# A change to a kernel

A Trainium2 kernel in Tile. Each change is traced through the code before it is run; then its result is given, and at the end why.

## The inputs

From the reference program:

~~~python
D_MODEL = 2048
BATCH = 1
SEQ = 512
DEPTH = 1
CHUNK = 64
D_RWKV = D_MODEL // 2
D_HGRN = D_MODEL - D_RWKV
RWKV_HEAD = 64
RWKV_HEADS = D_RWKV // RWKV_HEAD
DECAY_RANK = max(32, int(round(1.8 * D_RWKV ** 0.5 / 32)) * 32)
A_RANK = max(32, int(round(1.8 * D_RWKV ** 0.5 / 32)) * 32)
VRES_RANK = max(32, int(round(1.3 * D_RWKV ** 0.5 / 32)) * 32)
HGRN_EXPAND = 128
HGRN_HEADS = D_HGRN // HGRN_EXPAND
HGRN_HEAD_V = D_HGRN // HGRN_HEADS
RWKV_COLS = 4 * D_RWKV + DECAY_RANK + A_RANK
HGRN_COLS = 4 * D_HGRN
IN_COLS = RWKV_COLS + HGRN_COLS
ALPHA = (2 * DEPTH) ** 0.25
BETA = (8 * DEPTH) ** -0.25
LN_EPS = 1e-5
GN_EPS = 64e-5
RMS_EPS = 1e-5
LB_FLOOR = 1e-30
kernel_name = "rwkv7_hgrn2_parallel_deepnorm"
~~~

The reference program's inputs, by name, type and shape:

~~~text
x: float32 [1, 512, 2048]
w_in: float32 [1, 2048, 8320]
shift_mu: float32 [1, 4224]
w_decay0: float32 [1, 1024]
w_decay_up: float32 [1, 64, 1024]
a0: float32 [1, 1024]
a_up: float32 [1, 64, 1024]
k_k: float32 [1, 1024]
k_a: float32 [1, 1024]
r_k: float32 [1, 1024]
ln_x_w: float32 [1, 1024]
ln_x_b: float32 [1, 1024]
v_mix0: float32 [0, 1024]
v_mix_down: float32 [0, 1024, 32]
v_mix_up: float32 [0, 32, 1024]
lb_logits: float32 [1, 1024]
g_norm_w: float32 [1, 1024]
w_out: float32 [1, 2048, 2048]
ln_w: float32 [1, 2048]
ln_b: float32 [1, 2048]
~~~

## The kernel

This version passes the check below. Parts that the changes do not touch are left out, as marked.

~~~python
import math
import concourse.bass as bass
import concourse.tile as tile
from concourse import mybir
from concourse._compat import with_exitstack
F32 = mybir.dt.float32
F32R = mybir.dt.float32r
U8 = mybir.dt.uint8
AF = mybir.ActivationFunctionType
ALU = mybir.AluOpType
AX = mybir.AxisListType
PSUM = bass.MemoryType.PSUM
P = 128
T = 512
D = 2048
KT = D // P
DR = 1024
NPAIR = 8
NHEAD = 8
C = 64
NCH = T // C
LEVELS = (1, 2, 4, 8, 16)
DECAY = math.exp(-0.5)
ALPHA = 2.0 ** 0.25
LN_EPS = 1e-5
GN_EPS = 64e-5
RMS_EPS = 1e-5
HALF = 1024
PC_MU, PC_W0, PC_A0, PC_KK, PC_KA, PC_RK, PC_GW, PC_GB, PC_LB, PC_HW, NPC = (
    0, 33, 41, 49, 57, 65, 73, 81, 89, 97, 105)
def _order():
    o = [("w", 0)]
    for g in range(NPAIR // 2):
        for p in (2 * g, 2 * g + 1):
            o += [("k", p), ("r", p), ("v", p)]
            if g:
                o.append(("z", p - 2))
        o += [("q", 2 * g), ("f", 2 * g), ("g", 2 * g), ("i", g)]
        o += [("q", 2 * g + 1), ("f", 2 * g + 1), ("g", 2 * g + 1)]
    return o + [("z", NPAIR - 2), ("z", NPAIR - 1)]
SETS = {AF.Sigmoid: ("sigmoid",), AF.Tanh: ("exp", "sigmoid"), AF.Exp: ("exp",)}
class Plan:
    AFTER = {"pe": 0.2, "act": 0.145, "dve": 0.13, "pool": 0.06, "dma": 0.0, None: 0.1}
    TO_PE = 0.12
    LEAD = -0.35
    SLACK = 0.6
    EARLY = 0.5
    def __init__(self, room):
        self.clock = {"pe": 0.0, "dve": 0.0, "act": 0.0, "pool": 0.0, "dma": 0.0}
        self.table = None
        self.queues = []
        self.ready, self.busy = {}, {}
        self.room = room
        self.slots = {tag: [(0, 0.0)] * n for tag, n in room.items()}
        self.count, self.used = 0, {}
    def start(self, e, op):
        t = 0.0
        for r in op.reads:
            t = max(t, self.seen(r, e))
        for w in op.writes:
            x, by = self.busy.get(w, (0.0, e))
            if e != "pe" or by is None:
                t = max(t, x if by == e else x + self.AFTER[by])
        return t
    def seen(self, name, e):
        x, by = self.ready.get(name, (-1.0, None))
        if by == e == "pe":
            return x
        return x + self.AFTER[by] + (self.TO_PE if e == "pe" else 0.0)
    def best(self, op):
        c = []
        for e, cost, f in op.ways:
            if op.table and self.table not in op.table:
                cost += 1.3
            r = self.start(e, op)
            s = max(r, self.clock[e])
            c.append((s + cost, s, r, e, f))
        return min(c, key=lambda x: x[0])
    def issue(self, op, way=None):
        end, s, r, e, f = way or self.best(op)
        f()
        if op.table and self.table not in op.table:
            self.table = op.table[0]
        self.clock[e] = end
# ... lines 85 to 93 left out
    def fetched(self, tile, size):
        self.clock["dma"] = max(self.clock["dma"], self.clock["pe"]) + size * 128 / 360e3
        self.ready[tile.tensor.name] = (self.clock["dma"] + 2.0, "dma")
    def queue(self):
        self.queues.append([])
        return self.queues[-1]
    def add(self, queue, gen):
        queue.append([gen, None, False])
    def free(self, tag, n=1):
        return len(self.slots[tag]) >= n
    def step(self, th):
        now = self.clock["pe"]
        gen, item, held = th
        if not held:
            item = next(gen, StopIteration)
            if item is StopIteration:
                th[0] = None
                return True
            th[1:] = item, True
        if callable(item):
            if not item():
                return False
        else:
            way = self.best(item)
            end, s, r, e, f = way
# ... lines 119 to 124 left out
        th[2] = False
        return True
    def pump(self):
        moved = False
        for q in self.queues:
            while q and self.step(q[0]):
                moved = True
                if q[0][0] is None:
                    q.pop(0)
        return moved
    def until(self, test):
        idle = 0
        while not test():
            if self.pump():
                idle = 0
            else:
                self.clock["pe"] += 0.05
                idle += 1
                if idle > 4000:
                    raise RuntimeError("no thread can go on")
    def run(self, gen):
        for item in gen:
            if callable(item):
                self.until(item)
            else:
                self.issue(item)
class Op:
    def __init__(self, ways, reads, writes, table=None):
        def key(ap):
            return getattr(ap, "tensor", ap).name
        self.ways, self.table = ways, table
        self.reads, self.writes = [key(a) for a in reads], [key(a) for a in writes]
@with_exitstack
def mixer_kernel(ctx, tc, x_t, x_r, w_all, par, up, ln_wb, consts, hmask, out):
    nc = tc.nc
    pe, sc_e, dve, pool = nc.tensor, nc.scalar, nc.vector, nc.gpsimd
    cpool = ctx.enter_context(tc.tile_pool(name="cpool", bufs=1))
    spool = ctx.enter_context(tc.tile_pool(name="spool", bufs=1))
    ppool = ctx.enter_context(tc.tile_pool(name="ppool", bufs=1, space=PSUM))
    dpool = ctx.enter_context(tc.tile_pool(name="dpool", bufs=1, space=bass.MemoryType.DRAM))
    ctx.enter_context(tc.manual_schedule())
    uid = [0]
    def nm(s):
        uid[0] += 1
        return f"{s}{uid[0]}"
    PBUFS = {"main": 4, "acc": 2, "mix": 2}
    BUFS = {"t": 16, "q4": 6, "big": 1, "inv": 2, "ia": 1, "g": 4, "wr": 2, "wh": 3, "wl": 3, "pf": 1,
            "pc": 4, "up": 1, "uph": 1, "mv": 4, "rs": 8, "scan": 2, "sm": 2, "ksq": 2, "tot": 2}
    plan = Plan({**BUFS, **PBUFS})
    tags = {}
    def st(tag, shape, dt=F32):
        return spool.tile(shape, dt, tag=tag, name=nm(tag), bufs=BUFS[tag])
    def take(tag, shape=(P, T), dt=F32):
        if not plan.free(tag):
            raise RuntimeError(f"no room: {tag}")
        slot = min(plan.slots[tag])
        plan.slots[tag].remove(slot)
        if tag in PBUFS:
            t = ppool.tile(list(shape), dt, tag=tag, name=nm(tag), bufs=PBUFS[tag])
        else:
            t = st(tag, list(shape), dt)
        name = t.tensor.name
        plan.busy[name] = (slot[1], None)
        tags[name] = tag
        return t
    def drop(*tiles):
        for t in tiles:
            name = t.tensor.name
            plan.slots[tags.pop(name)].append((plan.used.get(name, plan.count), plan.busy[name][0]))
    def room(**need):
        return lambda: all(plan.free(tag, n) for tag, n in need.items())
    def has(S, *names):
        return lambda: all(n in S for n in names)
    def landed(*tiles):
        names = [getattr(t, "tensor", t).name for t in tiles]
        def test():
            now = plan.clock["pe"] + plan.LEAD
            if not plan.free("mix") or min(plan.slots["mix"])[1] + 0.15 > now:
                return False
            return all(n in plan.ready and plan.seen(n, "pe") <= now for n in names)
        return test
    def size(ap):
        n = 1
        for s in ap.shape[1:]:
            n *= s
        return n
    def mm(o, l, r, start=True, stop=True, **kw):
        n = max(size(l), size(r), 32) / (600.0 if size(l) > 64 else 900.0)
        return Op([("pe", n / 4 if r.dtype == F32R else n,
                    lambda: pe.matmul(o, l, r, start=start, stop=stop, **kw))], [l, r], [o])
    def tr(o, i):
        return Op([("pe", 0.11, lambda: pe.transpose(o, i, ident))], [i], [o])
    def act_way(o, i, f, scale=1.0, bias=0.0):
        cost = 0.1 + size(o) * 0.00083
        if f == AF.Copy:
            return "act", cost, lambda: sc_e.activation(o, i, f, scale=scale)
        return "act", cost, lambda: sc_e.activation(o, i, f, scale=scale, bias=bias)
    def act(o, i, f, scale=1.0, bias=0.0):
        return Op([act_way(o, i, f, scale, bias)], [i], [o], SETS.get(f))
    def dve_op(reads, o, f, n=None, per=0.00105):
        return Op([("dve", 0.08 + (n or size(o)) * per, f)], reads, [o])
    def tt(o, a, b, f=ALU.mult):
        return dve_op([a, b], o, lambda: dve.tensor_tensor(o, a, b, f))
    def ts(o, a, s1, s2, f1, f2=None):
        if f2 is None:
            return dve_op([a], o, lambda: dve.tensor_scalar(o, a, s1, None, f1), per=0.0008)
        return dve_op([a], o, lambda: dve.tensor_scalar(o, a, s1, s2, f1, f2), per=0.0008)
    def stt(o, a, s, b, f1, f2):
        return dve_op([a, b], o, lambda: dve.scalar_tensor_tensor(o, a, s, b, f1, f2))
    def red(o, i):
        return dve_op([i], o, lambda: dve.tensor_reduce(o, i, AX.X, ALU.add), size(i))
    def cpred(o, m, i):
        return dve_op([i], o, lambda: dve.copy_predicated(o, m, i))
    def dtr(o, i):
        return dve_op([i], o, lambda: dve.transpose(o, i))
    def dve_tt_way(o, a, b, f=ALU.mult):
        return "dve", 0.08 + size(o) * 0.00105, lambda: dve.tensor_tensor(o, a, b, f)
    def pool_tt_way(o, a, b, f=ALU.mult):
        return "pool", 0.1 + size(o) * 0.0022, lambda: pool.tensor_tensor(o, a, b, f)
    def pool_tt(o, a, b, f):
        return Op([pool_tt_way(o, a, b, f)], [a, b], [o])
    def rsqrt(o, i):
        return Op([("pool", 0.2 + size(o) * 0.166,
                    lambda: pool.tensor_tensor(o, i, mhalf[:, : size(o)], ALU.pow))], [i], [o])
    def memset(o, v):
        return Op([("pool", 0.1, lambda: pool.memset(o, v))], [], [o])
    def copy(o, i, scale=1.0):
        if scale != 1.0:
            f = lambda: dve.tensor_scalar(o, i, scale, None, ALU.mult)
        else:
            f = lambda: dve.tensor_copy(o, i)
        return Op([act_way(o, i, AF.Copy, scale), ("dve", 0.08 + size(o) * 0.00105, f)], [i], [o])
    splits = plan.queue()
    evacs = plan.queue()
    def split(hi, lo, raw):
        yield act(hi, raw, AF.Copy)
        yield tt(lo, raw, hi.bitcast(F32), ALU.subtract)
    def wide(tag):
        return spool.tile([P, T], F32R, tag=tag, name=nm(tag), bufs=KT)
# ... lines 264 to 266 left out
    QT = HALF // 2
    def load(j):
        if j < nload:
            raws[j] = st("wr", [P, HALF])
            nc.sync.dma_start(raws[j], w_all[j])
            plan.fetched(raws[j], 4 * HALF)
    def ready(i, tags=("wh", "wl")):
        if i < 2 * nload and i not in parts:
            parts[i] = tuple(st(t, [P, QT], F32R) for t in tags)
            def run():
                yield from split(*parts[i], raws[i // 2][:, i % 2 * QT : i % 2 * QT + QT])
                if i % 2:
                    load(i // 2 + 2)
            plan.add(splits, run())
    def three(ps, lh, ll, rh, rl, first, last):
        n = size(rh)
        for i, (l, r) in enumerate(((lh, rh), (lh, rl), (ll, rh))):
            plan.clock["pe"] += n / 2370.0
            pe.matmul(ps, l, r, start=first and i == 0, stop=last and i == 2)
            plan.pump()
        if last:
            plan.ready[ps.tensor.name] = plan.busy[ps.tensor.name] = (plan.clock["pe"], "pe")
    def by_now(t):
        n = t.tensor.name
        return n in plan.ready and plan.seen(n, "pe") <= plan.clock["pe"] + plan.LEAD
    def part(i, width):
        ready(i)
        hi, lo = parts[i]
        plan.until(lambda: by_now(lo))
        return (hi.rearrange("p (k c) -> p k c", c=width), lo.rearrange("p (k c) -> p k c", c=width))
    def main_ps(tags=("main",)):
        def test():
            now = plan.clock["pe"]
            return [t for t in tags if plan.free(t) and min(plan.slots[t])[1] + 0.15 <= now]
        plan.until(test)
        return take(min(test(), key=lambda t: min(plan.slots[t])[1]))
    def proj(u, hook=None):
        ps = main_ps()
# ... lines 305 to 316 left out
    def rows(q, width, lh, ll, fin, order=range(KT), hook=None, tags=("main",), early=None):
        pss = []
        per = QT // width
        for j in range(KT // per):
# ... lines 321 to 323 left out
            for t in range(4):
                if j == 0:
                    pss.append(main_ps(tags)[:, :width])
                if early:
                    for i in early[j][t - 1 : t]:
                        ready(q + i, ("t", "t") if i in IN_T else ("wh", "wl"))
                elif 0 < t < 3:
                    ready(q + j + t)
# ... lines 332 to 339 left out
    def unit(n=1):
        u = nunit[0]
        nunit[0] += n
        return u
    cst = cpool.tile([P, 4 * P + T + 32], F32, tag="cst", name="cst")
# ... lines 345 to 350 left out
    ones_r = cpool.tile([P, P], F32R, tag="ones_r", name="ones_r")
    hm = cpool.tile([P, 16 * len(LEVELS)], U8, tag="hm", name="hm")
    pr = cpool.tile([P, NPC], F32, tag="pr", name="pr")
    om = cpool.tile([P, 33], F32, tag="om", name="om")
    half = cpool.tile([P, 8, 8], F32, tag="half", name="half")
    mhalf = cpool.tile([P, 8], F32, tag="mhalf", name="mhalf")
    lw = cpool.tile([P, 6, 8], F32, tag="lw", name="lw")
    olb, lbm = lw[:, 4], lw[:, 5]
    HW0, HA0, HKA, HRK, HGW, HGB, HHW, HOKA = range(8)
    def hcol(i, p):
        return half[:, i, p : p + 1]
    def pcol(base, p):
        return pr[:, base + p : base + p + 1]
    def constants():
        raw = st("ksq", [P, T])[:, : 16 * len(LEVELS)]
        for t, a in ((pr, par), (cst, consts), (raw, hmask)):
            nc.sync.dma_start(t, a)
            plan.fetched(t, 4 * size(t))
        yield ts(om, pr[:, PC_MU : PC_MU + 33], -1.0, 1.0, ALU.mult, ALU.add)
        for i, c in enumerate((PC_W0, PC_A0, PC_KA, PC_RK, PC_GW, PC_GB, PC_HW)):
            yield ts(half[:, i], pr[:, c : c + 8], 0.5, None, ALU.mult)
        yield ts(half[:, HOKA], half[:, HKA], -1.0, 1.0, ALU.mult, ALU.add)
        yield memset(mhalf, -0.5)
        yield dve_op([raw], hm, lambda: dve.tensor_copy(hm, raw))
        yield act(ones_r, ones_blk, AF.Copy)
    def lower_bounds():
        l = pr[:, PC_LB : PC_LB + 8]
        yield tt(lw[:, 0], l, l, ALU.max)
        yield tt(lw[:, 1], l, lw[:, 0], ALU.subtract)
        yield act(lw[:, 1], lw[:, 1], AF.Exp)
        yield dve_op([lw], lw, lambda: dve.reciprocal(lw[:, 2], lw[:, 1]), 8)
        yield tt(lw[:, 2], lw[:, 2], lw[:, 1])
        yield tt(lw[:, 3], lw[:, 2], lw[:, 2], ALU.subtract)
        yield ts(lw[:, 4], lw[:, 3], -1.0, 1.0, ALU.mult, ALU.add)
        yield ts(lw[:, 5], lw[:, 3], 1e-30, None, ALU.max)
    def chunks(t):
        return t.rearrange("p (c s) -> p c s", s=C)
    RESERVE = 4
    def evac_room(n=1):
        return lambda: plan.free("t", n + RESERVE)
    def shift(ps, col, put):
        def run():
            yield evac_room()
            t = take("t")
            yield act(t, ps, AF.Identity, scale=om[:, col : col + 1])
            yield stt(t[:, 1:], ps[:, : T - 1], pcol(PC_MU, col), t[:, 1:], ALU.mult, ALU.add)
            drop(ps)
            put(t)
        plan.add(evacs, run())
    gated = [None] * KT
    SPILL = (0, 1, 2, 3, 4, 5, 8, 9, 10, 11, 12, 13)
    spill = dpool.tile([len(SPILL), P, T], F32, tag="spill", name="spill")
    def put_gated(k, g):
        gated[k] = g
        if k in SPILL:
            def run():
                yield lambda: by_now(g)
                nc.sync.dma_start(spill[SPILL.index(k)], g)
                drop(g)
            plan.add(stores, run())
    scores = {}
    ups = []
    def next_up():
        if len(ups) < NPAIR:
            upw = take("up", [P, 2, P])
            nc.sync.dma_start(upw, up[len(ups)])
            plan.fetched(upw, 8 * P)
            ups.append(upw)
    hc = [slice(64 * h, 64 * h + 64) for h in range(2)]
    def rwkv_prep(S, p):
        if p == 0:
            next_up()
        yield room(t=3, q4=2, uph=1, pf=1, rs=1, ksq=1)
        upw = ups[p]
        ar = take("q4", [P, NCH, 2 * C])
        bk = take("q4", [P, NCH, 2 * C])
        a, sg, kx2 = take("t"), take("t"), take("t")
        uph = take("uph", [P, 2, P], F32R)
        yield act(uph, upw, AF.Copy)
        for i, own in enumerate((slice(64, 128), slice(0, 64))):
            yield tt(uph[own, i], upw[own, i], uph[own, i].bitcast(F32), ALU.subtract)
        drop(upw)
        yield has(W, "wa")
        for i, (o, xs, own, h) in enumerate(((sg, wah, slice(0, 64), HW0), (a, aah, slice(64, 128), HA0))):
            yield landed(uph, xs, wal)
            if i == 0:
                next_up()
            ps = take("mix")
            yield mm(ps, uph[:, i], xs, stop=False)
            yield mm(ps, uph[own, i], wal[own], start=False)
            yield act(o, ps, AF.Tanh, scale=0.5, bias=hcol(h, p))
            drop(ps)
        drop(uph)
        yield Op([act_way(sg, sg, AF.Identity, bias=1.0),
                  ("dve", 0.08 + T * 0.0008, lambda: dve.tensor_scalar(sg, sg, 1.0, None, ALU.add))], [sg], [sg])
        yield Op([("dve", 1.15, lambda: dve.tensor_tensor_scan(sg, reset, sg, 0.0, ALU.mult, ALU.add))],
                 [sg], [sg])
        pf = take("pf", [P, NCH, C + 1])
        yield memset(pf[:, :, 0:1], 1.0)
        yield has(S, "k")
        k = S["k"]
        yield act(kx2, k, AF.Identity, scale=pcol(PC_KK, p))
        yield landed(kx2)
        pss = take("mix")
        for j in range(4):
            yield tr(pss[:, j * P : j * P + P], kx2[:, j * P : j * P + P])
        sq = take("ksq")
        yield act(sq, pss, AF.Square)
        drop(pss)
        rs = take("rs", [P, 8])
        yield red(rs, sq.rearrange("p (i f) -> p i f", f=64))
        yield ts(rs, rs, 1e-24, None, ALU.max)
        yield rsqrt(rs, rs)
        rn = sq
        yield act(pf[:, :, 1:], chunks(sg), AF.Exp, scale=-DECAY / 2)
        yield act(sg, sg, AF.Exp, scale=DECAY / 2)
        pinv = sg
        S["pc"] = pc = take("pc", [P, NCH])
        yield copy(pc, pf[:, :, C])
        yield copy(rn.rearrange("p (i f) -> p i f", f=64), rs[:, :, None].to_broadcast([P, 8, 64]))
        yield landed(rn)
        psn = take("mix")
        for j in range(4):
            yield tr(psn[:, j * P : j * P + P], rn[:, j * P : j * P + P])
        kap = kx2
        yield tt(kap, kap, psn)
        drop(psn, rs, sq)
        yield tt(ar[:, :, :C], chunks(kap), pf[:, :, :C])
        yield stt(kap, a, 1.0, kap, ALU.add, ALU.mult)
        yield stt(bk[:, :, :C], chunks(kap), 0.5, chunks(pinv), ALU.mult, ALU.mult)
        yield ts(a, a, hcol(HKA, p), hcol(HOKA, p), ALU.mult, ALU.add)
        yield tt(k, k, a)
        yield tt(bk[:, :, C:], chunks(k), chunks(pinv))
        drop(a, kap, pinv)
        o = S["ot"] = take("t")
        S["o"] = o.rearrange("p (j f) -> p j f", f=P)
        yield has(S, "r")
        r = S["r"]
        yield tt(ar[:, :, C:], chunks(r), pf[:, :, 1:])
        drop(pf)
        yield stt(r, r, hcol(HRK, p), k, ALU.mult, ALU.mult)
        drop(k)
        S["ar"], S["bk"] = ar, bk
        odd = p % 2
        if odd == 0:
            yield room(big=1)
            scores[p // 2] = take("big", [P, 32, P])
        sc = scores[p // 2]
        for c4 in range(0, NCH, 4):
            yield landed(bk, ar)
            yield room(mix=2)
            pss = [take("mix") for h in range(2)]
            for c in range(c4, c4 + 4):
                for h in range(2):
                    yield mm(pss[h][:, (c - c4) * P : (c - c4 + 1) * P], bk[hc[h], c], ar[hc[h], c])
            for h in range(2):
                i0 = odd * 16 + h * NCH + c4
                yield tt(sc[:, i0 : i0 + 4], pss[h].rearrange("p (i f) -> p i f", f=P),
                         mask_r[:, None, :].to_broadcast([P, 4, P]))
                drop(pss[h])
        S["scored"] = True
        yield has(S, "v")
        yield room(ksq=2)
        rh, rl = (take("ksq", [P, T], F32R) for _ in range(2))
        yield from split(rh, rl, r)
        yield landed(rh, rl, S["v"])
        psb = take("mix")
        yield mm(psb, ones_r, rh, stop=False)
        yield mm(psb, ones_r, rl, start=False)
        drop(rh, rl)
        yield tt(r, psb, S["v"])
        drop(psb)
        S["bv"] = r
    def rwkv_invert(sc):
        yield room(inv=2)
        a_i = take("inv", [64, 32, 32])
        tmp = take("inv", [64, HALF])
        for q in range(2):
            qs = slice(32 * q, 32 * q + 32)
            yield dtr(a_i[qs], sc[qs, :, qs].rearrange("p i t -> p t i"))
        yield memset(a_i.rearrange("p t s -> p (t s)")[:, ::33], 1.0)
        for i in range(1, 31):
            n = 31 - i
            w = tmp[:, : n * i].rearrange("p (t c) -> p t c", c=i)
            yield tt(w, a_i[:, i + 1 :, i, None].to_broadcast([64, n, i]),
                     a_i[:, i, None, :i].to_broadcast([64, n, i]))
            yield tt(a_i[:, i + 1 :, :i], a_i[:, i + 1 :, :i], w, ALU.add)
        t11 = tmp[0:32].rearrange("p (s i) -> p s i", i=32)
        yield dtr(t11, a_i[0:32].rearrange("p t s -> p s t"))
        for q in (1, 0):
            qs = slice(32 * q, 32 * q + 32)
            yield dtr(sc[qs, :, qs].rearrange("p i t -> p t i"), a_i[qs])
        drop(a_i)
        yt = tmp[32:64].rearrange("p (i f) -> p i f", f=32)
        for i0 in (0, 16):
            yield landed(sc, tmp)
            pt = take("mix")
            py = pt.rearrange("p (i f) -> p i f", f=32)
            for i in range(i0, i0 + 16):
                yield mm(py[32:64, i - i0], sc[0:32, i, 32:64], t11[:, :, i])
            yield copy(yt[:, i0 : i0 + 16], py[32:64])
            drop(pt)
        for i0 in (0, 16):
            yield landed(sc, tmp)
            pt = take("mix")
            px = pt.rearrange("p (i f) -> p i f", f=32)
            for i in range(i0, i0 + 16):
                q = 64 * (i % 2)
                yield mm(px[q : q + 32, i - i0], yt[:, i], sc[32:64, i, 32:64])
            for q in range(2):
                yield copy(sc[0:32, i0 + q : i0 + 16 : 2, 32:64], px[64 * q : 64 * q + 32, q::2])
            drop(pt)
        drop(tmp)
    def rwkv_scan(S, half, sc):
        yield has(S, "v")
        yield room(scan=1)
        pc, ar, bk, v = S["pc"], S["ar"], S["bk"], S["v"]
        o_all = S["o"]
        own = take("scan", [P, 8, P])
        zs, bts, bds, rt = [own[:, i] for i in range(3)], [own[:, 3], own[:, 4]], [own[:, 5], own[:, 6]], own[0:64, 7]
        zt = {}
        def turn(c):
            if c % 2 == 0:
                yield landed(v)
                pv = take("mix")
                yield tr(pv[:, :P], v[:, c * C : (c + 2) * C])
                for j in range(2):
                    zt[c + j] = zs[(c + j) % 3]
                    yield copy(zt[c + j][64:128], pv[64 * j : 64 * j + 64, :P])
                drop(pv)
            yield landed(bk)
            pb = take("mix")
            yield tr(pb[:, :P], bk[:, c])
            yield copy(bts[c % 2], pb[:, :P])
            drop(pb)
        yield from turn(0)
        bd = None
        for c in range(NCH):
            inst = [half * 16 + h * NCH + c for h in range(2)]
            z, bt = zt[c], bts[c % 2]
            yield lambda: plan.free("acc")
            px = take("acc")
            if c > 0:
                yield mm(px[:, :P], ar[:, c], bd)
            for h in range(2):
                yield mm(px[0:64, hc[h]], sc[64:128, inst[h], 0:64], z[64:128, hc[h]],
                         start=(c == 0), skip_group_check=True)
            yield copy(rt, px[0:64, :P], scale=-1.0)
            if c < NCH - 1:
                bn = bds[c % 2]
                if c == 0:
                    yield memset(bds[0], 0.0)
                    yield memset(bds[1], 0.0)
                else:
                    yield act(bn, bd, AF.Copy, scale=pc[:, c : c + 1])
                yield from turn(c + 1)
            yield landed(rt)
            psa = take("mix")
            for h in range(2):
                yield mm(psa[hc[h], 0:64], sc[0:64, inst[h], 0:64], rt[:, hc[h]])
            for h in range(2):
                yield copy(z[0:64, hc[h]], psa[hc[h], 0:64])
            drop(psa)
            if c < NCH - 1:
                yield landed(z, bt)
                pd = take("mix")
                for h in range(2):
                    yield mm(pd[hc[h], hc[h]], bt[:, hc[h]], z[:, hc[h]])
            for h in range(2):
                yield mm(px[64:128, hc[h]], sc[:, inst[h], 64:128], z[:, hc[h]],
                         start=(c == 0), skip_group_check=True)
            if c < NCH - 1:
                for h in range(2):
                    yield stt(bn[hc[h], hc[h]], pd[hc[h], hc[h]], pc[hc[h], c : c + 1],
                              bn[hc[h], hc[h]], ALU.mult, ALU.add)
                drop(pd)
                bd = bn
            yield copy(o_all[64 * (c % 2) : 64 * (c % 2) + 64, c // 2], px[64:128, :P])
            drop(px)
        drop(ar, bk, own, pc, v)
    def rwkv_finish(S, p):
        o_all = S["o"]
        yield room(sm=1, ksq=1)
        og = o_all.rearrange("p j (h i) -> p (j h) i", i=64)
        sm = take("sm", [P, 3, 8])
        sq = take("ksq", [P, 8, 64])
        yield red(sm[:, 0], og)
        yield ts(sm[:, 0], sm[:, 0], 1.0 / 64, None, ALU.mult)
        yield tt(og, og, sm[:, 0, :, None].to_broadcast([P, 8, 64]), ALU.subtract)
        yield act(sq, og, AF.Square)
        yield red(sm[:, 1], sq)
        yield ts(sm[:, 1], sm[:, 1], 1.0 / 64, GN_EPS, ALU.mult, ALU.add)
        yield rsqrt(sm[:, 2], sm[:, 1])
        yield tt(og, og, sm[:, 2, :, None].to_broadcast([P, 8, 64]))
        drop(sm, sq)
        yield has(S, "z", "bv")
        yield room(g=1, ksq=1)
        g = take("g")
        sz = take("ksq")
        z = S["z"]
        yield landed(o_all)
        po = take("mix")
        for j in range(4):
            yield tr(po[:, j * P : j * P + P], o_all[:, j])
        yield act(sz, z, AF.Tanh, scale=0.5)
        yield stt(g, po, hcol(HGW, p), S["bv"], ALU.mult, ALU.add)
        drop(po)
        yield stt(z, sz, 1.0, z, ALU.add, ALU.mult)
        yield stt(g, g, hcol(HGB, p), z, ALU.add, ALU.mult)
        drop(z, S["bv"], S["ot"], sz)
        put_gated(p, g)
    def rwkv_group(SS, grp):
        yield lambda: all("scored" in S for S in SS)
        sc = scores[grp]
        yield from rwkv_invert(sc)
        done = []
        def run(S, half):
            yield from rwkv_scan(S, half, sc)
            done.append(half)
            if len(done) == 2:
                drop(sc)
            plan.add(finishes, rwkv_finish(S, 2 * grp + half))
        for half in range(2):
            plan.add(scans[half], run(SS[half], half))
    def tiles(t):
        return t.rearrange("p (c t) -> p c t", t=P)
    def hgrn_head(S, h):
        yield has(S, "f", "q")
        yield room(t=1, q4=2, tot=2)
        q, f, k = S["q"], S["f"], S["k"]
        dt_ = take("t")
        dg = tiles(dt_)
        of = take("q4", [P, 6, P])
        qq = take("q4", [P, 16, 48])
        tots = [take("tot", [P, 256]) for _ in range(2)]
        yield memset(dt_, 0.0)
        yield copy(qq[:, :, :32], q.rearrange("p (b t) -> p b t", t=32))
        yield tt(q, q, f)
        yield copy(qq[:, :, 32:], q.rearrange("p (b j two) -> p b j two", b=16, two=2)[:, :, :, 1])
        near = of[:, 0].rearrange("p (c t) -> p c t", t=32)
        def blocks32(ps, n, moving):
            for b in range(16):
                c, g = b // 4, slice(b % 4 * 32, b % 4 * 32 + 32)
                yield mm(ps[g, c * n : c * n + n], k[:, b * 32 : b * 32 + 32], moving(b))
        def merge(m, w, scores):
            yield cpred(near.rearrange("p c (b two w) -> p c b two w", two=2, w=w)[:, :, :, 1],
                        hm[:, m * 16 : m * 16 + 16].rearrange("p (b w) -> p b w", w=w)[
                            :, None].to_broadcast([P, 4, 16 // w, w]),
                        scores.rearrange("p c (b w) -> p c b w", w=w))
        yield landed(k, qq)
        ps = take("mix")
        yield from blocks32(ps, 48, lambda b: qq[:, b])
        scores = ps[:, :192].rearrange("p (c t) -> p c t", t=48)
        yield tt(near, scores[:, :, :32], eye32[:, None, :].to_broadcast([P, 4, 32]))
        yield from merge(0, 1, scores[:, :, 32:])
        drop(ps, qq)
        tot = f
        for m, w in enumerate((2, 4, 8, 16, 32, 64, 128)):
            hw = w // 2
            nb = T // w
            qv = q.rearrange("p (b two w) -> p b two w", two=2, w=hw)
            kv = k.rearrange("p (b two w) -> p b two w", two=2, w=hw)
            tv = tot[:, : T // hw].rearrange("p (b two) -> p b two", two=2)
            yield tt(qv[:, :, 1], qv[:, :, 1], tv[:, :, 0:1].to_broadcast([P, nb, hw]))
            yield tt(kv[:, :, 0], kv[:, :, 0], tv[:, :, 1:2].to_broadcast([P, nb, hw]))
            nt = tots[m % 2]
            yield tt(nt[:, :nb], tv[:, :, 0], tv[:, :, 1])
            tot = nt
            if w == 128:
                break
            yield landed(q, k)
            ps = take("mix")
            if w < 32:
                yield from blocks32(ps, 16, lambda b: q[:, b * 32 : b * 32 + 32].rearrange(
                    "p (b two w) -> p b two w", two=2, w=w)[:, :, 1])
                yield from merge(m + 1, w, ps[:, :64].rearrange("p (c t) -> p c t", t=16))
                if w == 16:
                    for g in range(4):
                        gs = slice(g * 32, g * 32 + 32)
                        yield copy(dg[gs, :, gs], near[gs])
            else:
                n = P // (2 * w)
                for b in range(4 * n):
                    c, o = b // n, b * 2 * w
                    g = b % 2 * 64
                    at = (b // 2 if w == 64 else c) * w
                    yield mm(ps[g : g + w, at : at + w], k[:, o : o + w], q[:, o + w : o + 2 * w])
                for g in range(2):
                    part = ps[64 * g : 64 * g + w]
                    if w == 64:
                        yield copy(dg[:64, g::2, 64:], part[:, :P].rearrange("p (c t) -> p c t", t=w))
                    else:
                        yield copy(dg[64 * g : 64 * g + 32, :, 64 * g + 32 : 64 * g + 64],
                                   part[:, :P].rearrange("p (c t) -> p c t", t=w))
            drop(ps)
        kt, state = of[:, 0:3], of[:, 3:6]
        yield landed(k)
        ps = take("mix")
        for t in range(3):
            yield tr(ps[:, t * P : t * P + P], k[:, t * P : t * P + P])
        yield copy(kt, tiles(ps)[:, 0:3])
        drop(ps, k)
        yield has(S, "i")
        yield room(g=1, rs=1)
        i_all = S["i"]
        hs = slice(h % 2 * P, h % 2 * P + P)
        yield landed(i_all, of)
        ps = take("mix")
        for t in range(3):
            yield mm(ps[:, t * P : t * P + P], kt[:, t], i_all[:, t, hs])
        yield copy(state[:, 0], ps[:, :P])
        for t in (1, 2):
            yield stt(state[:, t], state[:, t - 1], tot[:, t : t + 1], ps[:, t * P : t * P + P], ALU.mult, ALU.add)
        drop(ps, f, *tots)
        yield landed(dg, of, q)
        po = take("mix")
        for t in range(4):
            o = po[:, t * P : t * P + P]
            yield mm(o, dg[:, t], i_all[:, t, hs], stop=(t == 0))
            if t:
                yield mm(o, q[:, t * P : t * P + P], state[:, t - 1], start=False)
        o2, g = q, take("g")
        yield act(o2, po, AF.Square)
        rs = take("rs", [P, 8])[:, :4]
        yield red(rs, tiles(o2))
        yield ts(rs, rs, 1.0 / P, 4.0 * RMS_EPS, ALU.mult, ALU.add)
        yield rsqrt(rs, rs)
        yield tt(tiles(o2), tiles(po), rs[:, :, None].to_broadcast([P, 4, P]))
        drop(po, of, dt_, rs)
        S["used"]()
        yield landed(o2)
        pn = take("mix")
        for j in range(4):
            yield tr(pn[:, j * P : j * P + P], o2[:, j * P : j * P + P])
        yield has(S, "g")
        yield stt(g, pn, hcol(HHW, h), S["g"], ALU.mult, ALU.mult)
        drop(S["g"], pn, o2)
        put_gated(8 + h, g)
    def silu2(ps, put):
        def run():
            yield evac_room()
            t = take("t")
            yield act(t, ps, AF.Tanh, scale=0.5)
            yield stt(t, t, 1.0, ps, ALU.add, ALU.mult)
            drop(ps)
            put(t)
        plan.add(evacs, run())
    def gates(ps, h, put):
        def run():
            yield evac_room(2)
            f, k = take("t"), take("t")
            yield act(f, ps, AF.Sigmoid)
            yield act(k, ps, AF.Sigmoid, scale=-1.0)
            drop(ps)
            yield ts(f, f, olb[:, h : h + 1], lbm[:, h : h + 1], ALU.mult, ALU.add)
            yield ts(k, k, olb[:, h : h + 1], None, ALU.mult)
            put(f, k)
        plan.add(evacs, run())
# ... lines 809 to 811 left out
    u0, u1 = unit(), unit()
    zero, warm = take("q4", [P, P]), take("mix", [P, P])
    WARM, T0 = 9, 4.0
    dve.memset(zero, 0.0)
# ... lines 816 to 820 left out
    def first(q, tag):
        if q >= 4:
            raw = take("g")
        elif q % 2 == 0:
            raws[q // 2] = st("wr", [P, HALF])
            raw = raws[q // 2][:, :QT]
        else:
            raw = raws[q // 2][:, QT:]
        src = w_all[q // 2, :, q % 2 * QT : q % 2 * QT + QT]
        def bring(c0, c1):
            nc.sync.dma_start(raw[:, c0:c1], src[:, c0:c1])
            plan.fetched(raw, 4 * (c1 - c0))
            def run():
                if q not in parts:
                    parts[q] = tuple(st(t, [P, QT], F32R) for t in ((tag, tag) if tag else ("wh", "wl")))
                hi, lo = parts[q]
                yield from split(hi[:, c0:c1], lo[:, c0:c1], raw[:, c0:c1])
                if c1 < QT:
                    return
                if q >= 4:
                    drop(raw)
                elif q % 2:
                    load(2 * u1 + 2 + q // 2)
            return run
        return bring
    def token(k):
        raw = take("t")
        nc.sync.dma_start(raw, x_t[:, k])
        plan.fetched(raw, 4 * T)
        def run():
            yield from split(xh[k], xl[k], raw)
            drop(raw)
        return run
    plan.clock["dma"] = 0.7
    arrive = []
    def fetch(k):
        a = []
        if k % 4 == 0:
            w0, w1 = first(4 * u0 + k // 4, None), first(4 * u1 + k // 4, "q4")
        if k == 0:
            a = [w0(0, P), token(k), w1(0, P), w0(P, QT), w1(P, QT)]
        elif k % 4 == 0:
            a = [w0(0, QT), token(k), w1(0, QT)]
        else:
            a = [token(k)]
        arrive.append(a)
# ... lines 867 to 870 left out
    for k in range(KT):
# ... lines 872 to 882 left out
        qs = (4 * u0 + k // 4, 4 * u1 + k // 4)
        plan.until(lambda: by_now(xl[k]) and all(q in parts and by_now(parts[q][1]) for q in qs))
        for ps, q in zip((ps0, ps1), qs):
            hi, lo = (a.rearrange("p (k c) -> p k c", c=P) for a in parts[q])
            three(ps, hi[:, k % 4], lo[:, k % 4], xh[k], xl[k], k == 0, k == KT - 1)
    wah, aah, wal = (cpool.tile([P, T], F32R, tag=n, name=n) for n in ("wah", "aah", "wal"))
    W = {}
    def put_wa(t):
        def run():
# ... lines 892 to 895 left out
            yield act(wah, f, AF.Copy)
            yield tt(wal[lo], f[lo], wah[lo].bitcast(F32), ALU.subtract)
            yield copy(t[lo], t[hi])
            yield act(aah, t, AF.Copy)
            yield tt(wal[hi], t[hi], aah[hi].bitcast(F32), ALU.subtract)
            drop(t, f)
            W["wa"] = True
            yield from lower_bounds()
        plan.add(evacs, run())
    shift(ps0, 32, put_wa)
# ... lines 906 to 908 left out
    def reload(n):
        while len(asked) < min(n, KT):
            k = korder[len(asked)]
            asked.append(k)
            if k in SPILL:
                plan.until(lambda: gated[k] is not None and plan.free("t", 1))
                gated[k] = take("t")
                nc.sync.dma_start(gated[k], spill[SPILL.index(k)])
                plan.fetched(gated[k], 4 * T)
    def split_gated(n):
        while len(whole) < min(n, KT):
            k = korder[len(whole)]
            reload(len(whole) + 5)
            plan.until(lambda: gated[k] is not None)
            gh[k], gl[k] = wide("xh"), wide("xl")
            plan.run(split(gh[k], gl[k], gated[k]))
            drop(gated[k])
            whole.append(k)
    def begin_out(j):
        reload(4)
        if j:
            split_gated(j)
    col0 = {"r": 0, "k": 8, "v": 16, "z": 24}
    SS = [{} for p in range(NPAIR)]
    HS = [{} for _ in range(NHEAD)]
    for name, j in _order()[1:]:
        if name == "i":
            ia = []
            def used(ia=ia):
                ia.append(None)
                if len(ia) == 3:
                    drop(ia[0])
            def fin(t, ps, ia=ia, j=j, used=used):
                def run():
                    if t == 0:
                        yield room(ia=1)
                        ia.append(take("ia", [P, 4, 2 * P]))
                    yield copy(ia[0][:, t], ps)
                    drop(ps)
                    if t == 3:
                        for S in HS[2 * j : 2 * j + 2]:
                            S.update(i=ia[0], used=used)
                plan.add(evacs, run())
# ... lines 952 to 959 left out
        if (name, j) == ("k", 0):
            ps = ps1
        else:
            ps = proj(unit(), begin_out if (name, j) == ("z", NPAIR - 1) else None)
        if name in col0:
            shift(ps, col0[name] + j, lambda t, S=SS[j], n=name: S.__setitem__(n, t))
        elif name == "f":
            gates(ps, j, lambda f, k, S=HS[j]: S.update(f=f, k=k))
        else:
            silu2(ps, lambda t, S=HS[j], n=name: S.__setitem__(n, t))
    sums, earlies, norms = plan.queue(), plan.queue(), plan.queue()
    stats = cpool.tile([P, 4, 5, 6], F32, tag="stats", name="stats")
# ... lines 972 to 974 left out
    POOL_COLS = (768, 640, 512, 512)
    blocks = [(0, 512), (512, 512), (1024, 512), (1536, 256), (1792, 256)]
    def keyed(op, reads, writes):
        op.reads, op.writes = reads, writes
        return op
    def cuts(c0, c1):
        return [(max(c0, d * T), min(c1, d * T + T)) for d in range(4) if max(c0, d * T) < min(c1, d * T + T)]
    def y_keys(t, c0, c1):
        return [f"y{t}_{c}" for c in range(c0 // 64, c1 // 64)]
    def premultiply(t, c0, c1):
        c0 = max(c0, POOL_COLS[t])
        if c0 < c1:
            y, w = ys[t][c0 // T][:, c0 % T : (c1 - 1) % T + 1], lnw[0][:, 0, c0:c1]
            k = y_keys(t, c0, c1)
            yield keyed(Op([dve_tt_way(y, y, w), pool_tt_way(y, y, w)], [], []), k, k)
    def finish(t):
# ... lines 991 to 996 left out
        def columns(c0, c1):
            y = ys[t][c0 // T][:, c0 % T : (c1 - 1) % T + 1]
            return y, lnw[0][:, 0, c0:c1], lnw[0][:, 1, c0:c1], out[t * P : t * P + P, c0:c1], y_keys(t, c0, c1)
        def early():
            yield keyed(pool_tt(mv[:, 3:4], mv[:, 2:3], rs, ALU.mult), k_n + k_r, k_m)
            for c0, c1 in cuts(0, POOL_COLS[t]):
                y, w, b, o, k = columns(c0, c1)
                n = c1 - c0
                yield keyed(Op([("act", 0.28 + n * 0.00083, lambda: sc_e.activation(
                    y, y, AF.Identity, scale=rs, bias=mv[:, 3:4]))], [], []), k + k_r + k_m, k)
                yield keyed(pool_tt(y, y, w, ALU.mult), k, k)
                yield keyed(pool_tt(y, y, b, ALU.add), k, k)
                nc.sync.dma_start(o, y)
        def late():
            cols = [columns(*c) for c in cuts(POOL_COLS[t], D)]
            yield from premultiply(t, *last_cols)
            for i in range(len(cols) + 1):
                if i < len(cols):
                    y, w, b, o, k = cols[i]
                    yield keyed(stt(y, w, mv[:, 2:3], y, ALU.mult, ALU.add), k + k_n, k)
                if i:
                    y, w, b, o, k = cols[i - 1]
                    yield keyed(stt(y, y, rs, b, ALU.mult, ALU.add), k + k_r, k)
                    nc.scalar.dma_start(o, y)
        plan.add(earlies, early())
        plan.add(norms, late())
    last_cols = (blocks[4][0], D)
    def row_out(t, b, ps, xr, last=True):
        c0, n = blocks[b]
        d, o = c0 // T, c0 % T
# ... lines 1027 to 1030 left out
        def run():
            yield keyed(stt(y, xr[:, o : o + n], ALPHA, ps, ALU.mult, ALU.add),
                        [xr.tensor.name, ps.tensor.name], k + [y.tensor.name])
            drop(ps)
            if last:
                drop(xr)
            plan.add(sums, rest())
            if b == 4:
                plan.add(sums, finish(t))
        def rest():
            yield keyed(Op([("dve", 0.07 + n * 0.00105, lambda: dve.bn_stats(stats[:, t, b], y))], [], []),
                        k, [f"stat{t}"])
            if b < 4:
                yield from premultiply(t, c0, c0 + n)
        plan.add(evacs, run())
    def residual(t, c0, n):
        xr = take("g")
        nc.sync.dma_start(xr, x_r[t, :, c0 : c0 + n])
        plan.fetched(xr, 4 * n)
        return xr
    xrs = {}
    def fin(t, ps, b):
        c0, n = blocks[b]
        if b == 0 and t == 0:
            for i in range(8):
                y2 = take("q4" if i < 6 else "inv", [P, 2, T])
                yt.extend((y2[:, 0], y2[:, 1]))
        row_out(t, b, ps, xrs[t], n == T)
    def ahead(j, b):
# ... lines 1060 to 1066 left out
        c0, n = blocks[b]
        t = j - (KT // 2 if n == T else 0) - 3
        if 0 <= t < 4:
            plan.until(room(g=1))
            xrs[t] = residual(t, c0, T)
    IN_T = (3, 4, 8, 9, 10, 11, 12, 13)
    early = ((2, 3, 4), (5,), (6,), (7, 8), (9, 10), (11, 12), (13, 14), (15,))
    for b in range(4):
        w = blocks[b][1]
        rows(4 * unit(w // P), w, gh, gl, lambda t, ps, b=b: fin(t, ps, b), korder, lambda j, b=b: ahead(j, b),
             ("main", "acc", "mix") if b else ("main",), early if b == 3 else None)
    last = 4 * unit(2)
    for t in range(4):
        sl = slice(t * P, t * P + P)
        ps = main_ps(("main", "acc", "mix"))[:, :256]
        for n, k in enumerate(korder):
            hi, lo = part(last + n // 2, 256)
            three(ps, gh[k][:, sl], gl[k][:, sl], hi[:, n % 2], lo[:, n % 2], n == 0, n == KT - 1)
        row_out(t, 4, ps, xrs[t])
    plan.until(lambda: not any(plan.queues))
def _layout(inputs):
    import numpy as np
# ... lines 1089 to 1095 left out
    def cols(m, c0, n, per):
        a = m[:, c0 : c0 + n].reshape(KT // per, per, P, n).transpose(0, 2, 1, 3)
        units.append(a.reshape(KT // per, P, per * n))
    first = {"w": 4 * DR, "r": 0, "k": DR, "v": 2 * DR, "z": 3 * DR,
             "q": hg, "f": hg + DR, "i": hg + 2 * DR, "g": hg + 3 * DR}
    for name, j in _order():
        n = 2 * P if name == "i" else P
        cols(w, first[name] + j * n, n, HALF // n)
    k_order = list(range(6)) + list(range(8, 14)) + [14, 6, 15, 7]
# ... lines 1105 to 1110 left out
    def ch(a):
        return a.reshape(-1, P).T
# ... lines 1113 to 1125 left out
    reset = np.tile(np.arange(T) % C != 0, (P, 1))
# ... lines 1127 to 1135 left out
def kernel(**inputs):
    import numpy as np
    import concourse.bacc as bacc
    from concourse.bass_utils import run_bass_kernel_spmd
    arrays = _layout(inputs)
    nc = bacc.Bacc("TRN2", target_bir_lowering=False, num_devices=1)
    args = [
        nc.dram_tensor(n, a.shape, mybir.dt.from_np(a.dtype), kind="ExternalInput").ap()
        for n, a in arrays.items()
    ]
    out = nc.dram_tensor("out", (T, D), F32, kind="ExternalOutput").ap()
# ... lines 1147 to 1151 left out
~~~

## The check

Each version is built for the chip and then run in the instruction-level simulator with its race detector on. The run must end, and the outputs must be finite and agree with the reference within bounds. A version can fail by a data race, a semaphore race, a deadlock, NaN or inf, wrong values, a read of memory that it has not written, or a refusal by the build. The simulator fills memory that was never written with NaN and refuses most reads of bytes that still belong to an earlier tile. Tile gives a tile its slot at its first write; tiles of one tag take their slots in the order in which the code first writes them, while other ready work may be reordered; a deadlock over slots is found when the kernel is built.

## Change 1, to the kernel above

~~~diff
--- before.py
+++ after.py
@@ -568,58 +568,80 @@
         o_all = S["o"]
         own = take("scan", [P, 8, P])
         zs, bts, bds, rt = [own[:, i] for i in range(3)], [own[:, 3], own[:, 4]], [own[:, 5], own[:, 6]], own[0:64, 7]
-        zt = {}
+        inst = [[half * 16 + h * NCH + c for h in range(2)] for c in range(NCH)]
+        bank = {}
         def turn(c):
+            pb = bank[c] = take("mix")
+            yield tr(pb[:, :P], bk[:, c])
             if c % 2 == 0:
-                yield landed(v)
-                pv = take("mix")
-                yield tr(pv[:, :P], v[:, c * C : (c + 2) * C])
+                yield tr(pb[:, P : 2 * P], v[:, c * C : (c + 2) * C])
+        def turned(c):
+            pb = bank.pop(c)
+            if c % 2 == 0:
                 for j in range(2):
-                    zt[c + j] = zs[(c + j) % 3]
-                    yield copy(zt[c + j][64:128], pv[64 * j : 64 * j + 64, :P])
-                drop(pv)
-            yield landed(bk)
-            pb = take("mix")
-            yield tr(pb[:, :P], bk[:, c])
+                    yield copy(zs[(c + j) % 3][64:128], pb[64 * j : 64 * j + 64, P : 2 * P])
             yield copy(bts[c % 2], pb[:, :P])
             drop(pb)
+        def from_v(c, ps, o):
+            for h in range(2):
+                yield mm(ps[hc[h], o : o + 64], sc[64:128, inst[c][h], 0:64], zs[c % 3][64:128, hc[h]])
+        yield landed(bk, v)
         yield from turn(0)
+        yield from turned(0)
+        yield landed(own)
+        ps = take("mix")
+        yield from from_v(0, ps, 0)
+        for h in range(2):
+            yield copy(zs[0][0:64, hc[h]], ps[hc[h], 0:64])
+        drop(ps)
         bd = None
         for c in range(NCH):
-            inst = [half * 16 + h * NCH + c for h in range(2)]
-            z, bt = zt[c], bts[c % 2]
+            more = c < NCH - 1
+            z, bt = zs[c % 3], bts[c % 2]
             yield lambda: plan.free("acc")
             px = take("acc")
             if c > 0:
                 yield mm(px[:, :P], ar[:, c], bd)
-            for h in range(2):
-                yield mm(px[0:64, hc[h]], sc[64:128, inst[h], 0:64], z[64:128, hc[h]],
-                         start=(c == 0), skip_group_check=True)
-            yield copy(rt, px[0:64, :P], scale=-1.0)
-            if c < NCH - 1:
+            if more and landed(bk, v)():
+                yield from turn(c + 1)
+            if c > 0:
+                yield stt(rt, px[0:64, :P], -1.0, z[0:64], ALU.mult, ALU.subtract)
+            else:
+                yield copy(rt, z[0:64], scale=-1.0)
+            if more:
                 bn = bds[c % 2]
                 if c == 0:
                     yield memset(bds[0], 0.0)
                     yield memset(bds[1], 0.0)
                 else:
                     yield act(bn, bd, AF.Copy, scale=pc[:, c : c + 1])
-                yield from turn(c + 1)
-            yield landed(rt)
+                if c + 1 not in bank:
+                    yield landed(bk, v)
+                    yield from turn(c + 1)
+                yield from turned(c + 1)
+            yield landed(own)
             psa = take("mix")
+            at = (64, 0) if c % 3 == 2 else (0, 64)
             for h in range(2):
-                yield mm(psa[hc[h], 0:64], sc[0:64, inst[h], 0:64], rt[:, hc[h]])
-            for h in range(2):
-                yield copy(z[0:64, hc[h]], psa[hc[h], 0:64])
+                yield mm(psa[hc[h], at[0] : at[0] + 64], sc[0:64, inst[c][h], 0:64], rt[:, hc[h]])
+            if more:
+                yield from from_v(c + 1, psa, at[1])
+                to = own[0:64, 0:3:2] if c % 3 == 2 else own[0:64, c % 3 : c % 3 + 2]
+                for h in range(2):
+                    yield copy(to[:, :, hc[h]], psa[hc[h], :P].rearrange("p (i v) -> p i v", v=64))
+            else:
+                for h in range(2):
+                    yield copy(z[0:64, hc[h]], psa[hc[h], at[0] : at[0] + 64])
             drop(psa)
-            if c < NCH - 1:
-                yield landed(z, bt)
+            if more:
+                yield landed(own)
                 pd = take("mix")
                 for h in range(2):
                     yield mm(pd[hc[h], hc[h]], bt[:, hc[h]], z[:, hc[h]])
             for h in range(2):
-                yield mm(px[64:128, hc[h]], sc[:, inst[h], 64:128], z[:, hc[h]],
+                yield mm(px[64:128, hc[h]], sc[:, inst[c][h], 64:128], z[:, hc[h]],
                          start=(c == 0), skip_group_check=True)
-            if c < NCH - 1:
+            if more:
                 for h in range(2):
                     yield stt(bn[hc[h], hc[h]], pd[hc[h], hc[h]], pc[hc[h], c : c + 1],
                               bn[hc[h], hc[h]], ALU.mult, ALU.add)
~~~

### Trace

1. The diff is one hunk in `rwkv_scan`.
- `zt` goes and `inst` becomes a per-chunk table.
- `turn` puts the `bk` and `v` transposes into one "mix" tile; `turned` evacuates it.
- New `from_v` writes the V-product into a "mix" tile at partitions `hc[h]`, not into `px`.
- A prologue parks chunk 0's product in `zs[0][0:64]`.
- `turn(c+1)` may run early under `if more and landed(bk, v)():`.
- `rt` becomes an `stt` of `px[0:64]` and `z[0:64]`.
- `psa` holds two column blocks (`at`), evacuated by one strided copy per head into `to`.
- `landed(rt)` and `landed(z, bt)` become `landed(own)`.

2. Is the arithmetic kept? Before, `px[0:64, hc[h]]` held (ar·bd) plus `sc[64:128, inst, 0:64]`ᵀ·`z[64:128, hc[h]]`, and `rt` was its negative. Now `from_v` uses the same operands, with output `ps[hc[h], o:o+64]` of shape [64, 64]. The copy moves it to `z[0:64, hc[h]]`. The `stt` gives (px·−1) − z, the same sum negated. At c=0, `rt` = −z[0:64], both heads written by the prologue. The values agree.

3. Does `at` match `to`?
- c=0: at=(0,64), to=`own[0:64, 0:2]`. Block 0 (U₀) goes to zs[0], block 1 (V-product 1) to zs[1].
- c=1: to=1:3. U₁ goes to zs[1], product 2 to zs[2].
- c=2: at=(64,0), to=`0:3:2`, slots 0 and 2. Columns 0:64 hold product 3, going to zs[0] = zs[3%3]. Columns 64:128 hold U₂, going to zs[2].
- c=5 repeats c=2: product 6 to zs[0], U₅ to zs[2].
- c=6: U₆ to zs[0], product 7 to zs[1].
- c=7: 7%3=1, at[0]=0, and the else branch copies columns 0:64 into zs[1].
Both sides of the copy are [64, 2, 64], and both blocks are written on both partition halves before the read. The later-dim step of 256 elements stays inside the 1024-element row.

4. Are the lower halves of `zs` ready and not overwritten early?
- `turned(0)` writes chunks 0, 1 to slots 0, 1.
- `turned(1)` writes only `bts[1]`, so `from_v(1)` finds slot 1 from the prologue.
- `turned(2)`, in trip 1, writes slots 2 and 0; chunk 0's last read of slot 0 was the final matmul of trip 0. Slot 1, the current `z`, is untouched.
- `turned(4)`, in trip 3, writes slots 1, 2 while `z` is slot 0.
- `turned(6)`, in trip 5, writes slots 0, 1 while `z` is slot 2.
Each `turned(c+1)` precedes `from_v(c+1)`. The upper half of slot (c+1)%3 last served chunk c−2, finished. `bts[(c+1)%2]` was last read by trip c−1's `pd`. All these accesses are on tile `own`, whose dependencies Tile tracks.

5. PSUM flags of `px`. The Trainium skill, "PSUM — Partial Sum Buffer", says a first matmul clears bits over the bank on the quadrants it writes, and data stays. For c>0, `mm(px[:, :P], ar[:, c], bd)` starts and sets the bits on all 128 partitions; the `px[64:128]` matmuls with `start=False` add, unchanged. At c=0, `px[0:64]` is now never written, and the else branch does not read it. `px[64:128, hc[0]]` then `hc[1]` both start and neither accumulates, so the final copy reads written columns 0:128.

6. Flags in `psa` and `pb`: every matmul there has `start=True, stop=True` and none accumulates. The two fp32 transposes write columns 0:128 and 128:256 of a [128, 512] bank. For odd c, `turned` reads only the first block.

7. Operand legality. The new `stt` has one PSUM input and one SBUF input, both starting at partition 0, with an immediate scalar and an SBUF output. Both ways of `copy` accept the partition move 64→0, since each operand takes its partitions from its own dim 0.

8. Can `take("mix")` raise "no room"? `landed` tests `plan.free("mix")`. In `step`, a callable that passes returns, and `pump`'s `while q and self.step(q[0])` advances the same generator at once, so no other thread intervenes. The inline `landed(bk, v)()` and the `take` in `turn` run in one `next`. Every new take follows a `landed`.

9. Slot deadlock? "mix" has 2 slots. A scan holds `bank[c+1]` from `turn` to `turned`, and between them it takes nothing: the second `landed` is skipped when `c + 1 in bank`. If both scans hold a slot, each reaches `turned` and drops it. `pd` is held only across matmuls and its `stt`. The score loop's `room(mix=2)` waits holding no "mix" slot. A slot is dropped only after its readers are issued, so issue order is a valid schedule. Part of `step` and `issue` is left out and is not guessed at.

10. TensorE neighbours inside `psa`. The sequence in trip 0:
- `mm(psa[0:64, 0:64], sc[0:64, …], rt[:, 0:64])`: operands at partitions 0–63, output quadrants 0–1.
- `mm(psa[64:128, 0:64], sc[0:64, …], …)`: operands at 0–63, quadrants 2–3.
- `from_v` h=0: `mm(psa[0:64, 64:128], sc[64:128, …], zs[1][64:128, …])`: operands at 64–127, quadrants 0–1.
- h=1: operands at 64–127, quadrants 2–3.
All four have K=64, M=64. The Trainium skill, "TensorE: Matmul & The Clock Gate", takes the row tile from the operands' start partition and says matmuls in distinct row groups run concurrently, starting and ending in order. So the third matmul, row tile 64, can overlap the first two, row tile 0.

11. Is that overlap harmful, and does anything prevent it? "PSUM — Partial Sum Buffer" says two TensorE writes from different row tiles of one tiling mode into one bank and quadrant raise the collision error, and that software must synchronise them. Disjoint columns do not help, and `psa` is one bank. Tile gives two TensorE instructions queue order only, which does not cover row tiles; separate PSUM tiles do. No reader sits between the second and third matmul to force a wait. `from_v`'s inputs (`sc`, `zs[1][64:128]`) were written before `rt`, so its waits are already met. This is an unguarded bank conflict in trips 0 to 6.

12. Did the passing code have such a pair? Its score loop mixes row tiles (`bk[hc[h], c]`) and gives each head its own `pss[h]`. Its `psa` held only row-tile-0 matmuls. Its `px` paired a full K=128 matmul with the row-64 one, a different tiling. The 64×64 pair across row tiles in one bank is new. The prologue `ps` holds only row tile 64 on different quadrants and is clear.

13. Weighing. Values, indices, flags, first writes and slots close in steps 2 to 9. The one fault is step 11: `psa` written from row tiles 0 and 64 with nothing between, first in trip c=0 of the first scan, present in the instruction stream on every schedule. The lines that would refuse it at build time are not among those printed, so the forecast is a PSUM bank conflict reported as a data race.

Verdict before the run: it fails with a data race (chance of passing: 30 in 100).

### Result

The version failed with a data race.

~~~text
PsumBankConflict: PSUM bank conflict (core 0): PE WRITE(mix277_1637) and the earlier PE WRITE(mix277_1637) both use PSUM bank 1, partitions 0-31, and nothing orders them: the earlier instruction is PE instruction #856 and engine PE is only synchronized with PE instructions through #845. PSUM collision: two Tensor Engine matmuls from different row tiles (stationary operands at SBUF partitions 0 and 64, tiling mode 64x64) write the same PSUM bank quadrant (partitions 0-63 and 0-63) without ordering. The PE array runs different row tiles of one tiling mode concurrently; on trn2 this is NRT error 1004 (PSUM_COLLISION) at 4 or more fp32 columns per matmul and silently wrong sums at 1-2 columns.
Prior Instruction I-1638 :  PE Matmult wait:S[Activation_49]>=117 out=[dt.float32@mix277_1637_set:[[512, 64], [1, 64]]] in=[dt.float32@scan264_1563_set+896:[[1024, 64], [1, 64]], dt.float32@big128_592_set:[[4096, 64], [1, 64]]] start_tensor_calc=True stop_tensor_calc=True tile_size=(64, 64) tile_position=(0, 0) 
Current Instruction I-1640 :  PE Matmult out=[dt.float32@mix277_1637_set+64:[[512, 64], [1, 64]]] in=[dt.float32@scan264_1563_set+65664:[[1024, 64], [1, 64]], dt.float32@big128_592_set+262272:[[4096, 64], [1, 64]]] start_tensor_calc=True stop_tensor_calc=True tile_size=(64, 64) tile_position=(64, 0) 
~~~

## Trying a fix

Step 11 found this fault. `mix277_1637` is `psa`: prior I-1638 is a U matmul at tile position (0, 0), current I-1640 is `from_v` head 0 at (64, 0), columns from 64, both on quadrants 0-1 of bank 1. The V-product needs its own PSUM tile.

~~~diff
--- before.py
+++ after.py
@@ -621,17 +621,19 @@
                 yield from turned(c + 1)
             yield landed(own)
+            yield room(mix=2 if more else 1)
             psa = take("mix")
-            at = (64, 0) if c % 3 == 2 else (0, 64)
+            if more:
+                pv = take("mix")
             for h in range(2):
-                yield mm(psa[hc[h], at[0] : at[0] + 64], sc[0:64, inst[c][h], 0:64], rt[:, hc[h]])
+                yield mm(psa[hc[h], 0:64], sc[0:64, inst[c][h], 0:64], rt[:, hc[h]])
             if more:
-                yield from from_v(c + 1, psa, at[1])
-                to = own[0:64, 0:3:2] if c % 3 == 2 else own[0:64, c % 3 : c % 3 + 2]
+                yield from from_v(c + 1, pv, 0)
+            for h in range(2):
+                yield copy(z[0:64, hc[h]], psa[hc[h], 0:64])
+            drop(psa)
+            if more:
                 for h in range(2):
-                    yield copy(to[:, :, hc[h]], psa[hc[h], :P].rearrange("p (i v) -> p i v", v=64))
-            else:
-                for h in range(2):
-                    yield copy(z[0:64, hc[h]], psa[hc[h], at[0] : at[0] + 64])
-            drop(psa)
+                    yield copy(zs[(c + 1) % 3][0:64, hc[h]], pv[hc[h], 0:64])
+                drop(pv)
             if more:
                 yield landed(own)
~~~

`psa` now sees only row tile 0 and `pv` only row tile 64, and two live tiles never share a bank. A scan briefly takes both "mix" slots, at once and holding none while it waits, as the score loop does; `bank[c + 1]` was dropped in `turned`. Each trip but the last has two more copies, to the same bytes as before. The remaining risk is a slot deadlock or a second fault hidden behind the first. Chance of passing: 87 in 100.

The patched version passed the check.

The run confirms that the detector accepts `psa` with row tile 0 and `pv` with row tile 64, and that no deadlock or second fault was hidden; the patched version was not run on a chip. The patch cures the fault. It gives up the shared tile and the one strided copy per head, and a scan now waits until both "mix" slots are free. The printed lines show no other such pair.

## Why change 1 failed

The rule is in the message and in the Trainium skill, "PSUM — Partial Sum Buffer": matmuls from different row tiles of one tiling mode must not write one bank and quadrant unsynchronised. At 64 columns a chip raises error 1004. Before the change the V-product went into `px`, beside a matmul that contracts over all 128 rows, and the row-tile-0 matmuls had `psa` to themselves.

The trace in hindsight. Steps 10 and 11 decided it: they listed the four matmuls in `psa` and paired row tile 0 with row tile 64. The result settles the doubt in step 13: the build accepted the kernel and the race detector reported the conflict. Step 9 rested partly on left-out lines of `step` and `issue`; the patched version takes two "mix" slots together where step 9's version took one, and still ends. The trace named no second fault, and the run showed none.

To carry over. When a change packs another matmul into an existing PSUM tile, compare the operands' start partitions and tile sizes of all matmuls writing that bank: with equal tile size, different row tiles and a shared output quadrant, two of them can collide even on disjoint columns unless a wait or an explicit drain orders them, because TensorE queue order alone does not separate them.
